# A change to a kernel

A Trainium2 kernel in raw Bass. Each change is traced through the code before it is run; then its result is given, and at the end why.

## The inputs

From the reference program:

~~~python
D_MODEL = 1024
BATCH = 1
SEQ = 512
DEPTH = 1
D_INNER = 2 * D_MODEL
SSD_HEAD_DIM = 64
SSD_HEADS = D_INNER // SSD_HEAD_DIM
SSD_GROUPS = 4
SSD_HEADS_PER_GROUP = SSD_HEADS // SSD_GROUPS
SSD_STATE = 128
CONV_WIDTH = 4
CHUNK = 128
XBC_WIDTH = D_INNER + 2 * SSD_GROUPS * SSD_STATE
DT_MIN = 0.001
DT_MAX = 0.1
POOL_WINDOWS = (2, 4, 8, 16)
POOL_GROUPS = len(POOL_WINDOWS)
POOL_WIDTH = D_MODEL
POOL_GROUP_WIDTH = POOL_WIDTH // POOL_GROUPS
N_BRANCHES = 2
D_FF = 4 * D_MODEL
N_MOD = 6
NORM_EPS = 1e-5
IN_SPLITS = (D_INNER,
             D_INNER + XBC_WIDTH,
             D_INNER + XBC_WIDTH + SSD_HEADS,
             D_INNER + XBC_WIDTH + SSD_HEADS + POOL_WIDTH)
IN_COLS = IN_SPLITS[-1] + N_BRANCHES * D_MODEL
DEPTH_2 = 2
CHUNK_2 = 64
N_META = 16
Q_BLOCK = 128
N_A = max(1, DEPTH_2 // 2)
N_B = DEPTH_2 - N_A
N_HEADS = 8
A_HEAD_DIM = D_MODEL // N_HEADS
A_KV_HEADS = 2
IDX_HEADS = 8
IDX_DIM = 64
TOPK_MAX = 256
A_Q = N_HEADS * A_HEAD_DIM
D_FF_2 = 2816
def setup_inputs(seed=0):
    out = dict(first_inputs(seed))
    for name, value in second_inputs(seed + 1).items():
        if name != "x":
            out[name + "_2"] = value
    return out
def setup_inputs(seed=0):
    import zlib
    import numpy as np
    out = dict(_drawn_inputs(seed))
    spreads = {}
    factors = {'conv_b': 6.65,
     'qn_a_2': 8.0,
     'kn_a_2': 8.0,
     'kn_b_2': 7.225,
     'qn_b_2': 8.0,
     'lam_q1_2': 64.0,
     'lam_k1_2': 64.0,
     'lam_q2_2': 8.0,
     'lam_k2_2': 5.276,
     'conv_b_2': 5.967,
     'subln_b_2': 2.734}
    for name, (base, spread) in spreads.items():
        noise = np.random.default_rng([zlib.crc32(name.encode()), seed]).standard_normal(out[name].shape)
        drawn = base * np.exp(spread * noise) if base else spread * noise
        out[name] = __import__('jax').numpy.asarray(drawn.astype(out[name].dtype))
    for name, factor in factors.items():
        out[name] = (out[name] * factor).astype(out[name].dtype)
    return out
~~~

## The kernel

This version passes the check below. Parts that the changes do not touch are left out, as marked.

~~~python
import math
from contextlib import ExitStack
import numpy as np
import concourse.bass as bass
from concourse import mybir
ALU = mybir.AluOpType
ACT = mybir.ActivationFunctionType
AX_X = mybir.AxisListType.X
F32 = mybir.dt.float32
F32R = mybir.dt.float32r
BF16 = mybir.dt.bfloat16
P = 128
D = 1024
KD = D // P
S = 512
META = 16
T = META + S
TH = T // 2
NT = S // P
BIG = 1e30
REMOVED = -3e38
TOP = 128
D_INNER = 2048
HEADS, HDIM, GROUPS, STATE = 32, 64, 4, 128
HPG = HEADS // GROUPS
GW = HPG * HDIM
XBC = D_INNER + 2 * GROUPS * STATE
NX, NZ = XBC // P, D_INNER // P
COL_Z, COL_XBC, COL_DT = 0, D_INNER, D_INNER + XBC
# ... lines 30 to 37 left out
NF = FF2 // P
# ... lines 39 to 49 left out
PG = -(-NROWS // P)
BASE = 16512
TILE = T * 4
TILE1 = S * 4
A_R = 0
A_HH = A_R + KD * TILE
A_HL = A_HH + KD * TILE
A_RING = A_HL + KD * TILE
A_CONST = A_RING + 6 * 4096
A_MISC = A_CONST + 6464
A_F = A_MISC + 7 * TILE
# ... lines 61 to 82 left out
        self.eng, self.sem, self.n, self.turn = eng, sem, 0, 0
# ... lines 84 to 89 left out
class Linear:
    def __init__(self, plan, groups, src, hi, lo, kts=(8,), cols=P, block1=True, kbase=None):
        self.U0, self.G0 = plan["U"], plan["G"]
        self.groups, self.src, self.hi, self.lo, self.kts, self.cols = groups, src, hi, lo, kts, cols
        self.upg = len(kts)
        self.block1 = block1
        self.kbase = kbase
        self.last = False
        plan["U"] += groups * self.upg
        plan["G"] += groups
def pair_loop(eng, link, lo, hi, body, per=0):
    t0, t1 = lo // 2, hi // 2
    if t1 - t0 > 1:
        with eng.Fori(0, t1 - t0) as r:
            start = link.n if link else 0
            if link:
                link.turn = r * per
            for par in range(2):
                body((r + t0) * 2 + par, r + t0, par)
            if link:
                assert link.n - start == per, (link.n - start, per)
                link.turn = 0
                link.n = start + per * (t1 - t0)
    else:
        for t in range(t0, t1):
            for par in range(2):
                body(2 * t + par, t, par)
    if hi % 2:
        body(hi - 1, hi // 2, 0)
def two_block_program(nc, I, out):
    ctx = ExitStack()
    with ctx:
        sems = {}
        def sem(name):
            if name not in sems:
                sems[name] = ctx.enter_context(nc.semaphore(name))
            return sems[name]
        def at(name, shape, dt, addr):
            return nc.alloc_sbuf_tensor_at(name, shape, dt, offset=BASE + addr)
        PS = ctx.enter_context(nc.psum_tensor("PS", [P, 8, 512], F32))
        def bank(b):
            return PS[:, b, :]
        R = at("resid", [P, KD, T], F32, A_R)
        HH = at("op_hi", [P, KD, T], F32R, A_HH)
        HL = at("op_lo", [P, KD, T], F32R, A_HL)
        wraw = [at(f"w_raw{i}", [P, 8, P], F32, A_RING + i * 4096) for i in range(2)]
        whi = [at(f"w_hi{i}", [P, 8, P], F32R, A_RING + 8192 + i * 4096) for i in range(2)]
        wlo = [at(f"w_lo{i}", [P, 8, P], F32R, A_RING + 16384 + i * 4096) for i in range(2)]
        mats = at("mats", [P, 5, P], F32, A_CONST)
        ident, tri, bdiag, ones = (mats[:, i, :] for i in range(4))
# ... lines 140 to 145 left out
        small = at("small", [P, 64], F32, A_CONST + 3072 + PG * 512 + 512)
# ... lines 147 to 150 left out
        et = [at(f"evac{i}", [P, T], F32, A_MISC + (3 + i) * TILE) for i in range(2)]
        vt = [at(f"norm_v{i}", [P, T], F32, A_MISC + (5 + i) * TILE) for i in range(2)]
        def pcol(name, i=0):
            return PC[:, bass.ds(ROWS[name] + i, 1)]
        F = A_F
        xin = at("x_in", [P, NT, D], F32, F)
        metain = at("meta_in", [META, D], F32, F + 16384)
        prow = at("param_rows", [P, PG, P], F32, F + 20480)
        xbc = at("xbc", [P, NX, S], F32, F)
# ... lines 160 to 167 stand in the diff
        mT = at("mT", [P, HPG, P], F32, A_S + 4096)
        xdt = at("xdt", [P, GW], F32, A_S + 8192)
        xdec = at("xdec", [P, GW], F32, A_S + 10240)
        xsb = at("x_tok", [P, GW], F32, A_S + 12288)
# ... lines 172 to 174 left out
        dtT = at("dtT", [HEADS, 4, S], F32, A_S + 19200)
        dtok = at("dt_tok", [P, 6, NT, HEADS], F32, A_S + 27392)
        wdt = at("dt_decay", [P, NT, HEADS], F32, A_S + 30464)
        dskip = at("d_skip", [P, HEADS], F32, A_S + 30976)
        cst = at("dt_consts", [HEADS, 4], F32, A_S + 31104)
# ... lines 180 to 219 left out
        GH = at("ff2_hi", [P, NF, T], F32R, F)
        GL = at("ff2_lo", [P, NF, T], F32R, F + NF * TILE)
        uu = [at(f"ff2_u{i}", [P, 2 + T], F32, F + 2 * NF * TILE + i * 2144) for i in range(2)]
        cc = [at(f"ff2_c{i}", [P, T], F32, F + 2 * NF * TILE + 4288 + i * TILE) for i in range(2)]
# ... lines 224 to 226 left out
        plan = {"U": 0, "G": 0}
        def wsrc(w, col0, rows=P):
            v = w.rearrange("(k p) n -> p k n", p=P)
            def src(g, t, par, j, kt, cols):
                return v[:, 8 * j:8 * j + kt, bass.ds(g * P + col0, cols)]
            return src
        w_in, w_bs, w_bp, w_out = I["w_in"][0], I["w_branch_ssd"][0], I["w_branch_pool"][0], I["w_out"][0]
# ... lines 234 to 241 left out
        def up2_src(w):
            v = w.rearrange("(k p) n -> p k n", p=P)
            def src(g, t, par, j, kt, cols):
# ... lines 245 to 252 stand in the diff
        L["bs"] = Linear(plan, KD, wsrc(w_bs, 0), YH, YL, kts=(8, 8))
        L["pw"] = Linear(plan, KD, pool_src, HH, HL, kts=(2,), kbase=lambda g: g // 2 * 2)
        L["bp"] = Linear(plan, KD, wsrc(w_bp, 0), PHh, PHl)
        L["out"] = Linear(plan, KD, wsrc(w_out, 0), HH, HL)
        for half in range(2):
# ... lines 258 to 270 left out
        def slot_of(l, t, par, j, ahead=0):
# ... lines 272 to 278 left out
        def acc_view(l, par, rows=P):
# ... lines 280 to 283 left out
        def load(sp, l):
            def body(g, t, par):
                for j, kt in enumerate(l.kts):
                    slot, fills = slot_of(l, t, par, j)
                    sp.wait_ge(sem("w_split"), unit_of(l, t, par, j) + 1)
                    sp.dma_start(wraw[slot][:, 0:kt, 0:l.cols], l.src(g, t, par, j, kt, l.cols)).then_inc(
                        sem(f"w_landed{slot}"), 16)
# ... lines 291 to 295 left out
        def split_hi(act, l, t, par, j):
            slot, fills = slot_of(l, t, par, j, 2)
            act.wait_ge(sem(f"w_landed{slot}"), fills * 16 + 16)
            act.wait_ge(sem("units_done"), unit_of(l, t, par, j) + 1)
            act.activation(whi[slot][:], wraw[slot][:], ACT.Copy).then_inc(sem("w_hi_ready"), 1)
        def split_lo(dve, l, t, par, j):
            slot, _ = slot_of(l, t, par, j, 2)
# ... lines 303 to 309 stand in the diff
                        act.wait_ge(sem("units_done"), unit_of(l, t, par, j) + 1)
                        evac(g, t, par)
                    if split or (par * l.upg + j) < 2 * l.upg - 2:
                        split_hi(act, l, t, par, j)
# ... lines 314 to 324 stand in the diff
                        post(g, t, par)
                    if split or (par * l.upg + j) < 2 * l.upg - 2:
                        split_lo(dve, l, t, par, j)
# ... lines 328 to 334 stand in the diff
        def evacuated(eng, l, t, par):
            eng.wait_ge(sem("evacuated"), t * 2 + (l.G0 + par + 3))
        def products_of(pe, l, t, par, ready=None):
            pe.wait_ge(sem("evacuated"), t * 2 + (l.G0 + par + 1))
            a = acc_of(l, par)
            cols = [(META, S)] if l.block1 else [(0, TH), (TH, TH)]
            if l.hi is not HH and l.block1:
                cols = [(0, S)]
            for j, kt in enumerate(l.kts):
                slot, _ = slot_of(l, t, par, j)
                pe.wait_ge(sem("w_split"), unit_of(l, t, par, j) + 3)
                for k in range(kt):
                    kk = 8 * j + k + (l.kbase(2 * t + par) if l.kbase else 0)
                    if ready:
                        pe.wait_ge(sem(ready[0]), ready[1] + kk + 1)
                    for w, x in ((whi, l.hi), (whi, l.lo), (wlo, l.hi)):
                        for h, (c0, cn) in enumerate(cols):
                            last = pe.matmul(a[0:l.cols, h, 0:cn], w[slot][:, k, 0:l.cols], x[:, kk, c0:c0 + cn],
# ... lines 353 to 366 stand in the diff
                "n6": (None, 5), "n7": (6, 6)}
        def norm_sum(pe, name, c0, count):
            pe.wait_ge(sem("sumsq_ready"), count)
            if c0:
                pe.matmul(bank(6), ones, sacc[:, META:T], start=True, stop=True).then_inc(sem("norm_sum"), 1)
# ... lines 372 to 387 left out
        def norm_rows(dve, link, name, c0, a, b, hi, lo, own):
# ... lines 389 to 402 left out
                dve.wait_ge(sem("norm_ready"), r0)
            value(0)
            for k in range(KD):
                if k + 1 < KD:
                    if k:
                        dve.wait_ge(sem("norm_ready"), r0 + k)
# ... lines 409 to 411 left out
                dve.tensor_tensor(lo[:, k, c0:T], vt[k % 2][:, c0:T], hi[:, k, c0:T].bitcast(F32),
# ... lines 413 to 445 stand in the diff
                    pool.wait_ge(sem("sumsq_ready"), t * 2 + (stats + par + 1))
            pair_loop(pool, link, 0, l.groups, body, 4 if stats is not None else 0)
# ... lines 448 to 487 left out
        def _(sp):
# ... lines 489 to 507 left out
            for name, src in (("qn_b_2", I["qn_b_2"]), ("kn_b_2", I["kn_b_2"].rearrange("(o p) -> o p", o=1))):
                r = ROWS[name]
                for half in range(2):
                    sp.dma_start(prow[r % P:r % P + 1, r // P, half * 64:half * 64 + 64], src).then_inc(
# ... lines 512 to 519 stand in the diff
            sp.dma_start(dskip[:], I["d_skip"].to_broadcast([P, HEADS])).then_inc(sem("small_in"), 16)
            for l in L.values():
                load(sp, l)
            for t in range(NT):
                sp.wait_ge(sem("out_ready"), t + 1)
                sp.dma_start(out[0, t * P:(t + 1) * P, :], otok[:, t, :]).then_inc(sem("out_written"), 16)
            sp.wait_ge(sem("out_written"), 16 * NT)
        @block.gpsimd
        def _(pool):
            link = Link(pool, sem("pool_link"))
            pool.memset(small[:, 0:1], EPS1).then_inc(sem("eps_set"), 1)
            pool.memset(small[:, 1:2], EPS2).then_inc(sem("eps_set"), 1)
            pool.sem_inc(sem("w_split"), 2)
            for b in range(2):
# ... lines 534 to 544 stand in the diff
                r = R[:, k, META:T]
                link(pool.tensor_tensor(sqt[:, META:T], r, r, ALU.mult))
# ... lines 547 to 554 stand in the diff
                    pool.wait_ge(sem("ssd_x"), i + 1)
                    if i == 0:
                        pool.wait_ge(sem("small_in"), 64)
                    dsk = dskip[:, g * HPG:(g + 1) * HPG].unsqueeze(2).to_broadcast([P, HPG, HDIM])
# ... lines 559 to 564 left out
                if 0 <= j < 16:
                    g = j // 4
                    if j % 4 == 0:
                        pool.wait_ge(sem("ssd_yT"), 4 * g + 4)
                        pool.wait_ge(sem("evacuated"), L["z"].G0 + 4 * g + 6)
                        acc = sacc if g % 2 == 0 else vt[0]
# ... lines 571 to 580 left out
            for k in range(KD):
                w = k // 2
                pool.wait_ge(sem("evacuated"), L["u"].G0 + k + 3)
# ... lines 584 to 593 left out
                link(pool.tensor_scalar(src[:, 2 * PAD:UPW], src[:, 2 * PAD:UPW], 0.5 ** (w + 1), None, ALU.mult))
# ... lines 595 to 615 stand in the diff
            resid_add(pool, link, "down1", L["down1"], 16)
            pool.wait_ge(sem("norm_sum"), 3)
            link(pool.memset(sacc[:, :], 0.0))
            for k in range(KD):
                pool.wait_ge(sem("x_normed"), k + 1)
                link(pool.tensor_tensor(sqt[:, :], R[:, k, :], R[:, k, :], ALU.mult))
                pool.tensor_tensor(sacc[:, :], sacc[:, :], sqt[:, :], ALU.add).then_inc(sem("sumsq_ready"), 1)
# ... lines 623 to 635 left out
            pool.wait_ge(sem("evacuated"), L["kw"].G0 + 3)
# ... lines 637 to 649 left out
            for r, name in enumerate(("lam_q1_2", "lam_k1_2", "lam_q2_2", "lam_k2_2")):
                if r == 0:
                    pool.wait_ge(sem("evacuated"), L["qb"].G0 + QH + 2)
                pool.dma_start(lamr[:, r, :], I[name].to_broadcast([P, 64])).then_inc(sem("lam_in"), 16)
            resid_add(pool, link, "ob", L["ob"], 48)
# ... lines 655 to 660 stand in the diff
            act.activation(PC[:, 512:NROWS], bank(5)[:, 0:NROWS - 512], ACT.Copy).then_inc(sem("params"), 1)
            act.wait_ge(sem("params"), 2)
            act.activation(small[:, 8:16], PC[:, ROWS["c"]:ROWS["c"] + 8], ACT.Silu).then_inc(sem("c_ready"), 1)
# ... lines 664 to 667 left out
            act.activation(R[:, :, 0:META], bank(6)[:, 0:KD * META].rearrange("p (k m) -> p k m", k=KD),
                           ACT.Copy).then_inc(sem("meta_turned"), 1)
            for u in range(2):
                act.wait_ge(sem(f"w_landed{u}"), 16)
                act.activation(whi[u][:], wraw[u][:], ACT.Copy).then_inc(sem("w_hi_ready"), 1)
            act.wait_ge(sem("eps_set"), 2)
            norm_root(act, "n0", META, EPS1)
            norm_hi(act, "n0", META, HH)
            def conv_in(g, t, par):
                act.wait_ge(sem("conv_done"), t * 2 + par + 1)
                act.activation(ub[par][:, 4:4 + S], acc_view(L["xbc"], par), ACT.Copy).then_inc(sem("evacuated"), 1)
# ... lines 679 to 685 stand in the diff
                    sem("evacuated"), 1)
            evac_loop(act, L["dt"], dt_in)
            act.wait_ge(sem("evacuated"), L["dt"].G0 + 3)
            act.activation(dtT[:, 1, :], dtT[:, 0, :], ACT.Abs).then_inc(sem("dt_act"), 1)
# ... lines 690 to 707 stand in the diff
                    act.wait_ge(sem("ssd_a"), i + 1)
# ... lines 709 to 729 left out
                act.activation(dst, acc_view(l, g % 2), f).then_inc(sem("evacuated"), 1)
# ... lines 731 to 746 left out
            evac_loop(act, L["gates"], lambda g, t, par: act.activation(
# ... lines 748 to 760 stand in the diff
                if g >= 2:
                    act.wait_ge(sem("pw_ready"), g - 1)
                act.activation(et[g % 2][:, 0:S], acc_view(l, g % 2), ACT.Copy,
                               scale=pcol("pool_scale", g)).then_inc(sem("evacuated"), 1)
                act.wait_ge(sem("evacuated"), l.G0 + g + 3)
# ... lines 766 to 772 stand in the diff
            resid_evac(act, "out", L["out"], 16)
            norm_root(act, "n1", META, EPS1)
            norm_hi(act, "n1", META, HH)
# ... lines 776 to 778 left out
                    act.activation(et[par][:, 0:S], acc_view(l, par), ACT.Relu).then_inc(sem("evacuated"), 1)
                def sq_hi(g, t, par, name=f"up{half}"):
                    act.wait_ge(sem(name + "_sq"), t * 2 + par + 3)
                    act.activation(tile_of(FH, g), vt[par][:, 0:S], ACT.Copy).then_inc(sem(name + "_hi"), 1)
# ... lines 783 to 794 left out
                    sem("evacuated"), 1)
# ... lines 796 to 799 left out
            act.wait_ge(sem("evacuated"), L["kw"].G0 + 3)
# ... lines 801 to 863 left out
            for k in range(KD):
                act.wait_ge(sem("A_o"), len(combosA))
                act.activation(HH[:, k, :], pa[:, k, :], ACT.Copy).then_inc(sem("oA_hi"), 1)
            resid_evac(act, "oa", L["oa"])
            def feed_forward(x, root_name):
                norm_root(act, root_name, 0, EPS2)
# ... lines 870 to 885 stand in the diff
            norm_root(act, "n5", 0, EPS2)
            norm_hi(act, "n5", 0, HH)
# ... lines 888 to 897 left out
            act.wait_ge(sem("evacuated"), L["qb"].G0 + QH + 2)
# ... lines 899 to 935 left out
        def _(pe):
# ... lines 937 to 943 left out
            pe.wait_ge(sem("x_in"), 16)
# ... lines 945 to 950 left out
            pe.wait_ge(sem("meta_in"), 16)
            for k in range(KD):
                last = pe.transpose(bank(6)[:, k * META:(k + 1) * META], metain[:, k * P:(k + 1) * P],
# ... lines 954 to 986 stand in the diff
# ... lines 987 to 1055 left out
            pe.wait_ge(sem("evacuated"), L["down1"].G0 + KD + 2)
# ... lines 1057 to 1079 left out
            pe.wait_ge(sem("evacuated"), L["kw"].G0 + 3)
# ... lines 1081 to 1137 left out
            pe.wait_ge(sem("A_o"), len(combosA))
# ... lines 1139 to 1145 stand in the diff
            for t, (t0, n, _, _) in enumerate(TT):
# ... lines 1147 to 1155 left out
            pe.wait_ge(sem("evacuated"), L["qb"].G0 + QH + 2)
# ... lines 1157 to 1173 left out
            pe.wait_ge(sem("B_o"), len(combosB))
# ... lines 1175 to 1183 stand in the diff
                    last = pe.transpose(PS[:, 4 + 2 * (t % 2) + k // 4, (k % 4) * P:(k % 4 + 1) * P],
                                        R[:, k, META + t * P:META + (t + 1) * P], ident)
                last.then_inc(sem("out_trans"), 1)
        @block.vector
        def _(dve):
            link = Link(dve, sem("dve_link"))
            dve.sem_inc(sem("conv_out"), 2)
            dve.sem_inc(sem("conv_done"), 2)
            dve.wait_ge(sem("mats_in"), 16)
            dve.tensor_copy(identb[:], ident).then_inc(sem("masks"), 1)
            dve.tensor_copy(maskb[:], mats[:, 4, :]).then_inc(sem("masks"), 1)
            for u in range(2):
# ... lines 1196 to 1201 stand in the diff
            r = ROWS["norm_mix_w"]
            dve.scalar_tensor_tensor(aff[:, 0:8], modc[:, 8:16], 1.0, PC[:, r:r + 8], ALU.add, ALU.mult).then_inc(
# ... lines 1204 to 1206 left out
            def conv(g, t, par):
# ... lines 1208 to 1211 left out
                link(dve.tensor_scalar(a[:], u[:, 4:4 + S], pcol("conv_w", 3 * NX + g), pcol("conv_b", g), ALU.mult,
                                       ALU.add))
                for k in (2, 1):
                    link(dve.scalar_tensor_tensor(a[:], u[:, 1 + k:1 + k + S], pcol("conv_w", k * NX + g), a[:],
# ... lines 1216 to 1249 stand in the diff
                if i < 16:
# ... lines 1251 to 1329 left out
                    dve.wait_ge(sem(name + "_hi"), t * 2 + par + 1)
                    dve.tensor_tensor(tile_of(FL, g), vt[par][:, 0:S], tile_of(FH[:].bitcast(F32), g),
                                      ALU.subtract).then_inc(sem(name + "_ready"), 1)
# ... lines 1333 to 1412 left out
            for k in range(KD):
                dve.wait_ge(sem("oA_hi"), k + 1)
                dve.tensor_tensor(HL[:, k, :], pa[:, k, :], HH[:, k, :].bitcast(F32), ALU.subtract).then_inc(
                    sem("oA_ready"), 1)
# ... lines 1417 to 1430 stand in the diff
                    link(dve.tensor_scalar(c[:, :], u[:, 2:2 + T], w(2), pcol("conv_b_2", t + (x * 2 * NF + par * NF)),
# ... lines 1432 to 1446 stand in the diff
            norm_rows(dve, link, "n5", 0, lambda k: pcol("kv_norm_g_2", k), None, HH, HL, True)
            norm_rows(dve, link, "n6", 0, lambda k: pcol("ln_attn_g_2", KD + k), None, QHh, QHl, False)
            post_loop(dve, L["kv"])
# ... lines 1450 to 1452 left out
            for a in range(2):
                ins = dve.tensor_tensor_reduce(lamr[:, 2 * a, :], lamr[:, 2 * a, :], lamr[:, 2 * a + 1, :], 1.0, 0.0,
# ... lines 1455 to 1511 left out
~~~

## The check

Each version is built for the chip and then run in the instruction-level simulator with its race detector on. The run must end, and the outputs must be finite and agree with the reference within bounds. A version can fail by a data race, a semaphore race, a deadlock, NaN or inf, wrong values, a read of memory that it has not written, or a refusal by the build. The simulator fills memory that was never written with NaN and refuses most reads of bytes that still belong to an earlier tile.

## Change 1, to the kernel above

~~~diff
--- before.py
+++ after.py
@@ -160,8 +160,12 @@
         xsT, bT, cT = xbc[:, 0:16, :], xbc[:, 16:20, :], xbc[:, 20:24, :]
         A_Z = F + 49664
         zT = at("z", [P, NZ, S], F32, A_Z)
-        wada = [at(f"w_ada{i}", [P, 8, 512], F32, A_Z + i * 16384) for i in range(2)]
         A_S = A_Z + 32768
+        wada = [at(f"w_ada{i}", [P, 8, 512], F32, a)
+                for i, a in enumerate((A_Z, A_Z + 16384, A_S + 8320, A_HL, F + 24576))]
+        ada_acc = [at(f"ada_acc{i}", [P, 512], F32, A_MISC + (5 + i % 2) * TILE if i < 4 else
+                      A_MISC + 6 * TILE if i == 4 else A_S + 8320 + (i - 5) * 2048 if i < 10 else
+                      A_MISC + (i - 7) * TILE) for i in range(12)]
         ub = [at(f"conv_in{i}", [P, 4 + S], F32, A_S + i * 2080) for i in range(2)]
         ca = [at(f"conv_acc{i}", [P, S], F32, A_S + 4160 + i * 2048) for i in range(2)]
         segb = at("seg", [P, HPG, P], F32, A_S)
@@ -245,8 +249,8 @@
                 return v[:, :, bass.ds(t * P + par * FF2, cols)]
             return src
         L = {}
+        L["dt"] = Linear(plan, 1, wsrc(w_in, COL_DT), HH, HL, cols=HEADS)
         L["xbc"] = Linear(plan, NX, wsrc(w_in, COL_XBC), HH, HL)
-        L["dt"] = Linear(plan, 1, wsrc(w_in, COL_DT), HH, HL, cols=HEADS)
         L["z"] = Linear(plan, NZ, wsrc(w_in, COL_Z), HH, HL)
         L["u"] = Linear(plan, KD, wsrc(w_in, COL_U), HH, HL)
         L["gates"] = Linear(plan, 16, wsrc(w_in, COL_G), HH, HL)
@@ -303,7 +307,7 @@
             dve.wait_ge(sem("w_hi_ready"), unit_of(l, t, par, j) + 3)
             dve.tensor_tensor(wlo[slot][:], wraw[slot][:], whi[slot][:].bitcast(F32), ALU.subtract).then_inc(
                 sem("w_split"), 1)
-        def evac_loop(act, l, evac, after=None, link=None, per=0):
+        def evac_loop(act, l, evac, after=None, link=None, per=0, first=0, between=None):
             def body(g, t, par, split=True):
                 for j in range(l.upg):
                     if j == l.upg - 1:
@@ -314,11 +318,14 @@
                     if j == l.upg - 1 and after:
                         after(g, t, par)
             n = l.groups - (2 if l.last else 0)
-            pair_loop(act, link, 0, n, body, per)
+            for g in range(first):
+                body(g, g // 2, g % 2)
+                between(g)
+            pair_loop(act, link, first, n, body, per)
             if l.last:
                 for par in range(2):
                     body(n + par, n // 2, par, False)
-        def post_loop(dve, l, post=None, link=None, per=0, after=None):
+        def post_loop(dve, l, post=None, link=None, per=0, after=None, first=0, between=None):
             def body(g, t, par, split=True):
                 for j in range(l.upg):
                     if j == l.upg - 1 and post:
@@ -328,7 +335,10 @@
                     if j == l.upg - 1 and after:
                         after(g, t, par)
             n = l.groups - (2 if l.last else 0)
-            pair_loop(dve, link, 0, n, body, per)
+            for g in range(first):
+                body(g, g // 2, g % 2)
+                between(g)
+            pair_loop(dve, link, first, n, body, per)
             if l.last:
                 for par in range(2):
                     body(n + par, n // 2, par, False)
@@ -353,14 +363,17 @@
                                              start=(j == 0 and k == 0 and w is whi and x is l.hi),
                                              stop=(j == l.upg - 1 and k == kt - 1 and w is wlo))
                 last.then_inc(sem("units_done"), 1)
-        def products(pe, l, ready):
+        def products(pe, l, ready, first=2, between=None):
             if ready:
-                ready = ("norm_ready", KD * NORM[ready[:2]][1]) if ready[:2] in NORM else (ready, 0)
-            first = l.groups if l.kbase else min(2, l.groups)
+                if isinstance(ready, str):
+                    ready = ("norm_ready", KD * NORM[ready[:2]][1]) if ready[:2] in NORM else (ready, 0)
+            first = l.groups if l.kbase else min(first, l.groups)
             for g in range(first):
-                products_of(pe, l, g // 2, g % 2, ready)
+                products_of(pe, l, g // 2, g % 2, ready if g < 2 or l.kbase else None)
+                if between:
+                    between(g)
             if l.groups > first:
-                pair_loop(pe, None, 2, l.groups, lambda g, t, par: products_of(pe, l, t, par))
+                pair_loop(pe, None, first, l.groups, lambda g, t, par: products_of(pe, l, t, par))
         def tile_of(buf, g):
             return buf[:, bass.ds(g, 1), :].rearrange("p o n -> p (o n)")
         NORM = {"n0": (0, 0), "n1": (1, 1), "n2": (2, None), "n3": (3, 2), "n4": (4, 3), "n5": (5, 4),
@@ -413,33 +426,43 @@
                                   ALU.subtract).then_inc(sem("norm_ready"), 1)
         def apart(pool):
             pool.wait_ge(sem("eps_set"), 2)
+        def times_c(dve, link, u):
+            w, acc = wada[u], ada_acc[u]
+            dve.wait_ge(sem(f"ada_in{u}"), 16)
+            link(dve.tensor_scalar(acc[:], w[:, 0, :], small[:, 8:9], None, ALU.mult))
+            for k in range(1, KD):
+                ins = dve.scalar_tensor_tensor(acc[:], w[:, k, :], small[:, 8 + k:9 + k], acc[:], ALU.mult, ALU.add)
+                if k < KD - 1:
+                    link(ins)
+                else:
+                    ins.then_inc(sem("ada_acc"), 1)
+        ADDED = {name: KD * n for n, name in enumerate(("bs", "bp", "out", "down0", "down1", "oa", "f0d", "ob", "f1d"))}
         def resid_evac(act, name, l, gate=None):
             c0 = META if l.block1 else 0
             def evac(g, t, par):
-                act.wait_ge(sem(name + "_upd"), t * 2 + par + 1)
+                act.wait_ge(sem("added"), t * 2 + (ADDED[name] + par + 1))
                 dst = et[par][:, c0:T] if l.block1 else halves(et[par][:, :])
                 scale = 1.0 if gate is None else modc[:, bass.ds(g + gate, 1)]
                 act.activation(dst, acc_view(l, par), ACT.Copy, scale=scale).then_inc(sem("evacuated"), 1)
             evac_loop(act, l, evac)
-            act.wait_ge(sem(name + "_upd"), l.groups + 2)
+            act.wait_ge(sem("added"), ADDED[name] + l.groups + 2)
         def resid_add(pool, link, name, l, stats=None):
             c0 = META if l.block1 else 0
             if stats is not None:
                 pool.wait_ge(sem("norm_sum"), stats // KD)
                 pool.wait_ge(sem("gn_sum"), 4)
                 link(pool.memset(sacc[:, c0:T], 0.0))
-            pool.sem_inc(sem(name + "_upd"), 2)
             def body(g, t, par):
                 evacuated(pool, l, t, par)
                 apart(pool)
                 r = R[:, bass.ds(g, 1), c0:T].rearrange("p o n -> p (o n)")
                 e = et[par][:, c0:T]
                 if stats is None:
-                    pool.tensor_tensor(r, r, e, ALU.add).then_inc(sem(name + "_upd"), 1)
+                    pool.tensor_tensor(r, r, e, ALU.add).then_inc(sem("added"), 1)
                 else:
                     link(pool.tensor_tensor(e, r, e, ALU.add))
                     squared = link.mark(pool.tensor_tensor(sqt[:, c0:T], e, e, ALU.mult))
-                    pool.tensor_copy(r, e).then_inc(sem(name + "_upd"), 1)
+                    pool.tensor_copy(r, e).then_inc(sem("added"), 1)
                     pool.wait_ge(link.sem, squared)
                     pool.tensor_tensor(sacc[:, c0:T], sacc[:, c0:T], sqt[:, c0:T], ALU.add).then_inc(
                         sem("sumsq_ready"), 1)
@@ -512,8 +535,6 @@
                         sem("rows_in"), 16)
                     n += 16
             rows_in[0] = n
-            sp.dma_start(xin[:], I["x"][0].rearrange("(t p) d -> p t d", p=P)).then_inc(sem("x_in"), 16)
-            sp.dma_start(metain[:], I["meta_tokens_2"]).then_inc(sem("meta_in"), 16)
             sp.dma_start(inv_count[:], I["const_inv_count"]).then_inc(sem("small_in"), 16)
             sp.dma_start(cst[:, 0:1], I["dt_bias"].rearrange("o h -> h o")).then_inc(sem("small_in"), 16)
             sp.dma_start(cst[:, 1:2], I["a_log"].rearrange("o h -> h o")).then_inc(sem("small_in"), 16)
@@ -534,11 +555,14 @@
                 pool.memset(ub[b][:, 0:4], 0.0).then_inc(sem("conv_pad"), 1)
             link(pool.memset(sacc[:, META:T], 0.0))
             def load_ada(u):
-                if u >= 2:
-                    pool.wait_ge(sem("ada_done"), u - 1)
-                pool.dma_start(wada[u % 2][:], I["w_ada"][0].rearrange("(k p) n -> p k n", p=P)[:, :, u * 512:u * 512 + 512]
-                               ).then_inc(sem(f"ada_in{u % 2}"), 16)
-            for u in range(4):
+                slot = u if u < 5 else (u - 5) % 2
+                if u >= 7:
+                    pool.wait_ge(sem("ada_late"), u - 6)
+                elif u >= 5:
+                    pool.wait_ge(sem("ada_acc"), u - 4)
+                pool.dma_start(wada[slot][:], I["w_ada"][0].rearrange("(k p) n -> p k n", p=P)[:, :, u * 512:u * 512 + 512]
+                               ).then_inc(sem(f"ada_in{slot}"), 16)
+            for u in range(5):
                 load_ada(u)
             for k in range(KD):
                 pool.wait_ge(sem("x_turned"), k + 1)
@@ -547,8 +571,18 @@
                 pool.tensor_tensor(sacc[:, META:T], sacc[:, META:T], sqt[:, META:T], ALU.add).then_inc(
                     sem("sumsq_ready"), 1)
                 pool.wait_ge(sem("sumsq_ready"), k + 1)
-            for u in range(4, 12):
+            for u in range(5, 7):
                 load_ada(u)
+            pool.wait_ge(sem("ada_acc"), 4)
+            for u in range(5, 12):
+                w = wada[(u - 5) % 2]
+                pool.wait_ge(sem(f"ada_in{(u - 5) % 2}"), 16 * ((u - 5) // 2 + 2))
+                link(pool.tensor_tensor(w[:], w[:], small[:, 8:16].unsqueeze(2).to_broadcast([P, KD, 512]), ALU.mult))
+                for half in (4, 2):
+                    link(pool.tensor_tensor(w[:, 0:half, :], w[:, 0:half, :], w[:, half:2 * half, :], ALU.add))
+                pool.tensor_tensor(ada_acc[u][:], w[:, 0, :], w[:, 1, :], ALU.add).then_inc(sem("ada_late"), 1)
+                if u + 2 < 12:
+                    load_ada(u + 2)
             for i in range(24):
                 if i < 16:
                     g, c = STEPS[i]
@@ -595,21 +629,20 @@
                 pool.tensor_tensor(up[:, k, PAD:UPW], src[:, PAD:UPW], up[:, k, PAD:UPW], ALU.subtract).then_inc(
                     sem("pooled"), 1)
                 pool.wait_ge(sem("pooled"), k + 1)
-            pool.sem_inc(sem("bs_upd"), 2)
+            pool.sem_inc(sem("added"), 2)
             def gate_ssd(g, t, par):
                 evacuated(pool, L["bs"], t, par)
                 apart(pool)
                 z = tile_of(zT, g)
-                pool.tensor_tensor(z, z, et[par][:, 0:S], ALU.mult).then_inc(sem("bs_upd"), 1)
+                pool.tensor_tensor(z, z, et[par][:, 0:S], ALU.mult).then_inc(sem("added"), 1)
             pair_loop(pool, None, 0, KD, gate_ssd)
-            pool.sem_inc(sem("bp_upd"), 2)
             def gate_pool(g, t, par):
                 evacuated(pool, L["bp"], t, par)
                 apart(pool)
                 link(pool.tensor_tensor(et[par][:, 0:S], tile_of(zT, g + 8), et[par][:, 0:S], ALU.mult))
                 apart(pool)
                 z = tile_of(zT, g)
-                pool.tensor_tensor(z, z, et[par][:, 0:S], ALU.add).then_inc(sem("bp_upd"), 1)
+                pool.tensor_tensor(z, z, et[par][:, 0:S], ALU.add).then_inc(sem("added"), 1)
             pair_loop(pool, link, 0, KD, gate_pool, 2)
             resid_add(pool, link, "out", L["out"], 8)
             resid_add(pool, link, "down0", L["down0"])
@@ -655,6 +688,8 @@
             resid_add(pool, link, "f1d", L["f1d"])
         @block.scalar
         def _(act):
+            act.dma_start(xin[:], I["x"][0].rearrange("(t p) d -> p t d", p=P)).then_inc(sem("x_in"), 16)
+            act.dma_start(metain[:], I["meta_tokens_2"]).then_inc(sem("meta_in"), 16)
             act.sem_inc(sem("evacuated"), 2)
             act.wait_ge(sem("rows_turned"), 1)
             act.activation(PC[:, 0:512], bank(4), ACT.Copy).then_inc(sem("params"), 1)
@@ -679,7 +714,6 @@
             def conv_silu(g, t, par):
                 act.wait_ge(sem("conv_done"), t * 2 + par + 3)
                 act.activation(tile_of(xbc, g), ca[par][:], ACT.Silu).then_inc(sem("conv_out"), 1)
-            evac_loop(act, L["xbc"], conv_in, conv_silu)
             def dt_in(g, t, par):
                 act.wait_ge(sem("small_in"), 64)
                 act.activation(dtT[:, 0, :], acc_view(L["dt"], par, HEADS), ACT.Identity, bias=cst[:, 0:1]).then_inc(
@@ -690,18 +724,25 @@
             act.activation(cst[:, 2:3], cst[:, 1:2], ACT.Exp).then_inc(sem("dt_act"), 1)
             act.wait_ge(sem("dt_act"), 2)
             act.activation(dtT[:, 1, :], dtT[:, 1, :], ACT.Exp, scale=-1.0).then_inc(sem("dt_act"), 1)
-            act.wait_ge(sem("dt_u"), 1)
-            act.activation(dtT[:, 3, :], dtT[:, 2, :], ACT.Ln).then_inc(sem("dt_act"), 1)
-            act.wait_ge(sem("dt_trans"), 1)
-            act.activation(dtok[:, 0:2, :, :].rearrange("p a t h -> p (a t h)"), bank(6)[:, 0:256], ACT.Copy).then_inc(
-                sem("dt_tok"), 1)
-            act.wait_ge(sem("dt_sums"), 1)
-            act.activation(dtok[:, 2:4, :, :].rearrange("p a t h -> p (a t h)"), bank(7)[:, 0:256], ACT.Copy).then_inc(
-                sem("dt_tok"), 1)
-            act.activation(dtok[:, 4:6, :, :].rearrange("p a t h -> p (a t h)"), bank(7)[:, 0:256], ACT.Exp).then_inc(
-                sem("dt_tok"), 1)
-            act.wait_ge(sem("dt_diff"), 1)
-            act.activation(wdt[:], wdt[:], ACT.Exp).then_inc(sem("dt_tok"), 1)
+            def dt_steps(g):
+                sums = bank(5)[:, 0:256]
+                if g == 1:
+                    act.wait_ge(sem("dt_u"), 1)
+                    act.activation(dtT[:, 3, :], dtT[:, 2, :], ACT.Ln).then_inc(sem("dt_act"), 1)
+                elif g == 4:
+                    act.wait_ge(sem("dt_trans"), 1)
+                    act.activation(dtok[:, 0:2, :, :].rearrange("p a t h -> p (a t h)"), bank(6)[:, 0:256],
+                                   ACT.Copy).then_inc(sem("dt_tok"), 1)
+                elif g == 6:
+                    act.wait_ge(sem("dt_sums"), 1)
+                    act.activation(dtok[:, 2:4, :, :].rearrange("p a t h -> p (a t h)"), sums, ACT.Copy).then_inc(
+                        sem("dt_tok"), 1)
+                    act.activation(dtok[:, 4:6, :, :].rearrange("p a t h -> p (a t h)"), sums, ACT.Exp).then_inc(
+                        sem("dt_tok"), 1)
+                elif g == 7:
+                    act.wait_ge(sem("dt_diff"), 1)
+                    act.activation(wdt[:], wdt[:], ACT.Exp).then_inc(sem("dt_tok"), 1)
+            evac_loop(act, L["xbc"], conv_in, conv_silu, first=8, between=dt_steps)
             for i in range(24):
                 if i < 16:
                     g, c = STEPS[i]
@@ -748,13 +789,13 @@
                 tile_of(zT, g), acc_view(L["gates"], par), ACT.Sigmoid).then_inc(sem("evacuated"), 1))
             def branch_evac(name):
                 def evac(g, t, par):
-                    act.wait_ge(sem(name + "_upd"), t * 2 + par + 1)
+                    act.wait_ge(sem("added"), t * 2 + (ADDED[name] + par + 1))
                     act.activation(et[par][:, 0:S], acc_view(L[name], par), ACT.Copy).then_inc(sem("evacuated"), 1)
                 return evac
             act.wait_ge(sem("pooled"), KD)
             evac_loop(act, L["bs"], branch_evac("bs"), lambda g, t, par: act.activation(
                 tile_of(HH[:, :, META:T], g), tile_of(up[:, :, PAD:UPW], g), ACT.Copy).then_inc(sem("pooled_hi"), 1))
-            act.wait_ge(sem("bs_upd"), KD + 2)
+            act.wait_ge(sem("added"), ADDED["bs"] + KD + 2)
             for g in range(KD):
                 l = L["pw"]
                 act.wait_ge(sem("units_done"), l.U0 + g + 1)
@@ -766,7 +807,7 @@
                 act.activation(PHh[:, g, :], et[g % 2][:, 0:S], ACT.Copy).then_inc(sem("pw_hi"), 1)
                 split_hi(act, l, g // 2, g % 2, 0)
             def mixed_hi(g, t, par):
-                act.wait_ge(sem("bp_upd"), t * 2 + par + 3)
+                act.wait_ge(sem("added"), t * 2 + (ADDED["bp"] + par + 3))
                 act.activation(tile_of(HH[:, :, META:T], g), tile_of(zT, g), ACT.Copy).then_inc(sem("mixed_hi"), 1)
             act.wait_ge(sem("pw_ready"), KD)
             evac_loop(act, L["bp"], branch_evac("bp"), mixed_hi)
@@ -870,16 +911,16 @@
                 norm_hi(act, root_name, 0, HH)
                 l = L[f"f{x}u"]
                 def u_in(g, t, par):
-                    act.wait_ge(sem(f"f{x}_conv"), t * 2 + par + 1)
+                    act.wait_ge(sem("ff_conv"), t * 2 + (2 * NF * x + par + 1))
                     act.activation(halves(uu[par][:, 2:2 + T]), acc_view(l, par), ACT.Copy).then_inc(
                         sem("evacuated"), 1)
                 def gate(g, t, par):
                     if par:
-                        act.wait_ge(sem(f"f{x}_conv"), t * 2 + 3)
-                        act.activation(cc[0][:, :], cc[0][:, :], ACT.Silu).then_inc(sem(f"f{x}_silu"), 1)
-                        act.wait_ge(sem(f"f{x}_v"), t + 1)
-                        act.activation(tile_of(GH, t), cc[1][:, :], ACT.Copy).then_inc(sem(f"f{x}_hi"), 1)
-                act.wait_ge(sem(f"f{x}_pad"), 2)
+                        act.wait_ge(sem("ff_conv"), t * 2 + (2 * NF * x + 3))
+                        act.activation(cc[0][:, :], cc[0][:, :], ACT.Silu).then_inc(sem("ff_silu"), 1)
+                        act.wait_ge(sem("ff_v"), t + (NF * x + 1))
+                        act.activation(tile_of(GH, t), cc[1][:, :], ACT.Copy).then_inc(sem("ff_hi"), 1)
+                act.wait_ge(sem("ff_pad"), 2 * x + 2)
                 evac_loop(act, l, u_in, gate)
                 resid_evac(act, f"f{x}d", L[f"f{x}d"])
             feed_forward(0, "n4")
@@ -954,33 +995,34 @@
                                     ident[0:META, 0:META])
             last.then_inc(sem("meta_trans"), 1)
             def modulation(u):
-                pe.wait_ge(sem(f"ada_in{u % 2}"), 16 * (u // 2 + 1))
+                pe.wait_ge(sem("ada_acc" if u < 5 else "ada_late"), u + 1 if u < 5 else u - 4)
                 for m in range(4):
-                    for k in range(KD):
-                        last = pe.matmul(bank(7)[:, 4 * u + m:4 * u + m + 1], wada[u % 2][:, k, m * P:(m + 1) * P],
-                                         small[:, 8 + k:9 + k], start=(k == 0), stop=(k == KD - 1))
+                    last = pe.matmul(bank(7)[:, 4 * u + m:4 * u + m + 1], ada_acc[u][:, m * P:(m + 1) * P],
+                                     ones[:, 0:1], start=True, stop=True)
                 last.then_inc(sem("ada_done"), 1)
-            pe.wait_ge(sem("c_ready"), 1)
-            for u in range(4):
-                modulation(u)
             pe.wait_ge(sem("meta_turned"), 1)
             pe.wait_ge(sem("x_turned"), KD)
             norm_sum(pe, "n0", META, 8)
-            products(pe, L["xbc"], "n0_ready")
+            for u in range(4):
+                modulation(u)
+            products(pe, L["dt"], "n0_ready")
+            def dt_steps(g):
+                a_tok = dtok[:, 1, :, :].rearrange("p t h -> p (t h)")
+                if g == 4:
+                    pe.wait_ge(sem("dt_done"), 1)
+                    for a in range(2):
+                        for t in range(NT):
+                            last = pe.transpose(bank(6)[:, (a * NT + t) * HEADS:(a * NT + t + 1) * HEADS],
+                                                dtT[:, a, t * P:(t + 1) * P], ident[0:HEADS, 0:HEADS])
+                    last.then_inc(sem("dt_trans"), 1)
+                elif g == 5:
+                    pe.wait_ge(sem("dt_tok"), 1)
+                    pe.matmul(bank(5)[:, 0:P], tri, a_tok, start=True, stop=True)
+                    pe.matmul(bank(5)[:, P:2 * P], ones, a_tok, start=True, stop=True).then_inc(sem("dt_sums"), 1)
+            products(pe, L["xbc"], None, 6, dt_steps)
             for u in range(4, 12):
                 modulation(u)
-            products(pe, L["dt"], "n0_ready")
-            pe.wait_ge(sem("dt_done"), 1)
-            for a in range(2):
-                for t in range(NT):
-                    last = pe.transpose(bank(6)[:, (a * NT + t) * HEADS:(a * NT + t + 1) * HEADS],
-                                        dtT[:, a, t * P:(t + 1) * P], ident[0:HEADS, 0:HEADS])
-            last.then_inc(sem("dt_trans"), 1)
-            pe.wait_ge(sem("dt_tok"), 1)
             pe.wait_ge(sem("mod_ready"), 2)
-            a_tok = dtok[:, 1, :, :].rearrange("p t h -> p (t h)")
-            pe.matmul(bank(7)[:, 0:P], tri, a_tok, start=True, stop=True)
-            pe.matmul(bank(7)[:, P:2 * P], ones, a_tok, start=True, stop=True).then_inc(sem("dt_sums"), 1)
             pe.wait_ge(sem("dt_tok"), 4)
             pe.wait_ge(sem("conv_out"), NX + 2)
             pe.wait_ge(sem("masks"), 2)
@@ -1139,7 +1181,7 @@
             products(pe, L["oa"], "oA_ready")
             norm_sum(pe, "n4", 0, 40)
             products(pe, L["f0u"], "n4_ready")
-            products(pe, L["f0d"], "f0_ready")
+            products(pe, L["f0d"], ("ff_ready", 0))
             norm_sum(pe, "n5", 0, 48)
             products(pe, L["kv"], "n5_ready")
             pe.wait_ge(sem("evacuated"), L["kv"].G0 + 16 + 2)
@@ -1175,9 +1217,9 @@
             products(pe, L["ob"], "oB_ready")
             norm_sum(pe, "n7", 0, 56)
             products(pe, L["f1u"], "n7_ready")
-            products(pe, L["f1d"], "f1_ready")
+            products(pe, L["f1d"], ("ff_ready", NF))
             for t in range(NT):
-                pe.wait_ge(sem("f1d_upd"), KD + 2)
+                pe.wait_ge(sem("added"), ADDED["f1d"] + KD + 2)
                 if t >= 2:
                     pe.wait_ge(sem("out_ready"), t - 1)
                 for k in range(KD):
@@ -1196,6 +1238,11 @@
                 dve.wait_ge(sem("w_hi_ready"), u + 1)
                 dve.tensor_tensor(wlo[u][:], wraw[u][:], whi[u][:].bitcast(F32), ALU.subtract).then_inc(
                     sem("w_split"), 1)
+            dve.wait_ge(sem("c_ready"), 1)
+            for u in range(4):
+                if u >= 2:
+                    dve.wait_ge(sem("ada_done"), u - 1)
+                times_c(dve, link, u)
             dve.wait_ge(sem("params"), 2)
             dve.wait_ge(sem("ada_done"), 4)
             link(dve.tensor_tensor(modc[:, 0:16], bank(7)[:, 0:16], PC[:, 0:16], ALU.add))
@@ -1216,34 +1263,42 @@
                                                   ALU.mult, ALU.add))
                 dve.scalar_tensor_tensor(a[:], u[:, 1:1 + S], pcol("conv_w", g), a[:], ALU.mult,
                                          ALU.add).then_inc(sem("conv_done"), 1)
-            post_loop(dve, L["xbc"], conv, link, 6)
+            post_loop(dve, L["dt"])
+            evacuated(dve, L["dt"], 0, 0)
+            v, y, u, l = (dtT[:, j, :] for j in range(4))
+            e = vt[0][0:HEADS, 0:S]
+            def dt_steps(g):
+                if g == 0:
+                    dve.wait_ge(sem("dt_act"), 3)
+                    dve.tensor_scalar(u, y, 1.0, None, ALU.add).then_inc(sem("dt_u"), 1)
+                    times_c(dve, link, 4)
+                elif g == 2:
+                    dve.wait_ge(sem("dt_act"), 4)
+                    link(dve.tensor_scalar(u, u, 1.0, None, ALU.subtract))
+                    link(dve.tensor_scalar(e, u, 0.0, None, ALU.is_equal))
+                    link(dve.tensor_scalar(u, u, 1e-30, None, ALU.max))
+                    link(dve.reciprocal(u, u))
+                elif g == 3:
+                    link(dve.tensor_tensor(l, l, y, ALU.mult))
+                    link(dve.tensor_tensor(l, l, u, ALU.mult))
+                    link(dve.tensor_tensor(e, e, y, ALU.mult))
+                    link(dve.tensor_tensor(l, l, e, ALU.add))
+                    link(dve.tensor_scalar(v, v, 0.0, None, ALU.max))
+                    link(dve.tensor_tensor(v, v, l, ALU.add))
+                    dve.tensor_scalar(y, v, cst[:, 2:3], -1.0, ALU.mult, ALU.mult).then_inc(sem("dt_done"), 1)
+                elif g == 6:
+                    dve.wait_ge(sem("dt_tok"), 3)
+                    dve.tensor_tensor(wdt[:], dtok[:, 3, :, :], dtok[:, 2, :, :], ALU.subtract).then_inc(
+                        sem("dt_diff"), 1)
+                elif g == 7:
+                    dve.wait_ge(sem("dt_tok"), 4)
+                    link(dve.tensor_tensor(wdt[:], wdt[:], dtok[:, 0, :, :], ALU.mult))
+            post_loop(dve, L["xbc"], conv, link, 6, first=8, between=dt_steps)
             dve.wait_ge(sem("ada_done"), 12)
             link(dve.tensor_tensor(modc[:, 16:48], bank(7)[:, 16:48], PC[:, 16:48], ALU.add))
             r = ROWS["norm_mlp_w"]
             dve.scalar_tensor_tensor(aff[:, 8:16], modc[:, 32:40], 1.0, PC[:, r:r + 8], ALU.add, ALU.mult).then_inc(
                 sem("mod_ready"), 1)
-            post_loop(dve, L["dt"])
-            evacuated(dve, L["dt"], 0, 0)
-            v, y, u, l = (dtT[:, j, :] for j in range(4))
-            e = vt[0][0:HEADS, 0:S]
-            dve.wait_ge(sem("dt_act"), 3)
-            dve.tensor_scalar(u, y, 1.0, None, ALU.add).then_inc(sem("dt_u"), 1)
-            dve.wait_ge(sem("dt_act"), 4)
-            link(dve.tensor_scalar(u, u, 1.0, None, ALU.subtract))
-            link(dve.tensor_scalar(e, u, 0.0, None, ALU.is_equal))
-            link(dve.tensor_scalar(u, u, 1e-30, None, ALU.max))
-            link(dve.reciprocal(u, u))
-            link(dve.tensor_tensor(l, l, y, ALU.mult))
-            link(dve.tensor_tensor(l, l, u, ALU.mult))
-            link(dve.tensor_tensor(e, e, y, ALU.mult))
-            link(dve.tensor_tensor(l, l, e, ALU.add))
-            link(dve.tensor_scalar(v, v, 0.0, None, ALU.max))
-            link(dve.tensor_tensor(v, v, l, ALU.add))
-            dve.tensor_scalar(y, v, cst[:, 2:3], -1.0, ALU.mult, ALU.mult).then_inc(sem("dt_done"), 1)
-            dve.wait_ge(sem("dt_tok"), 3)
-            dve.tensor_tensor(wdt[:], dtok[:, 3, :, :], dtok[:, 2, :, :], ALU.subtract).then_inc(sem("dt_diff"), 1)
-            dve.wait_ge(sem("dt_tok"), 4)
-            link(dve.tensor_tensor(wdt[:], wdt[:], dtok[:, 0, :, :], ALU.mult))
             def by_head(ap):
                 return ap.rearrange("p (h d) -> p h d", h=HPG)
             for i in range(24):
@@ -1417,14 +1472,15 @@
             post_loop(dve, L["oa"])
             def feed_forward(x, name):
                 for b in range(2):
-                    dve.memset(uu[b][:, 0:2], 0.0).then_inc(sem(f"f{x}_pad"), 1)
-                dve.sem_inc(sem(f"f{x}_conv"), 2)
+                    dve.memset(uu[b][:, 0:2], 0.0).then_inc(sem("ff_pad"), 1)
+                if not x:
+                    dve.sem_inc(sem("ff_conv"), 2)
                 norm_rows(dve, link, name, 0, lambda k: pcol("ln_ffn_g_2", x * KD + k), None, HH, HL, True)
                 l = L[f"f{x}u"]
                 def conv2(g, t, par):
                     evacuated(dve, l, t, par)
                     if not par:
-                        dve.wait_ge(sem(f"f{x}_pad"), 2)
+                        dve.wait_ge(sem("ff_pad"), 2 * x + 2)
                     u, c = uu[par], cc[par]
                     def w(k):
                         return pcol("conv_w_2", t + ((x * 3 + k) * 2 * NF + par * NF))
@@ -1432,15 +1488,15 @@
                                            ALU.mult, ALU.add))
                     link(dve.scalar_tensor_tensor(c[:, :], u[:, 1:1 + T], w(1), c[:, :], ALU.mult, ALU.add))
                     dve.scalar_tensor_tensor(c[:, :], u[:, 0:T], w(0), c[:, :], ALU.mult, ALU.add).then_inc(
-                        sem(f"f{x}_conv"), 1)
+                        sem("ff_conv"), 1)
                 def gated(g, t, par):
                     if par:
-                        dve.wait_ge(sem(f"f{x}_silu"), t + 1)
-                        dve.wait_ge(sem(f"f{x}_conv"), t * 2 + 4)
-                        dve.tensor_tensor(cc[1][:, :], cc[0][:, :], cc[1][:, :], ALU.mult).then_inc(sem(f"f{x}_v"), 1)
-                        dve.wait_ge(sem(f"f{x}_hi"), t + 1)
+                        dve.wait_ge(sem("ff_silu"), t + (NF * x + 1))
+                        dve.wait_ge(sem("ff_conv"), t * 2 + (2 * NF * x + 4))
+                        dve.tensor_tensor(cc[1][:, :], cc[0][:, :], cc[1][:, :], ALU.mult).then_inc(sem("ff_v"), 1)
+                        dve.wait_ge(sem("ff_hi"), t + (NF * x + 1))
                         dve.tensor_tensor(tile_of(GL, t), cc[1][:, :], tile_of(GH[:].bitcast(F32), t),
-                                          ALU.subtract).then_inc(sem(f"f{x}_ready"), 1)
+                                          ALU.subtract).then_inc(sem("ff_ready"), 1)
                 post_loop(dve, l, conv2, link, 4, after=gated)
                 post_loop(dve, L[f"f{x}d"])
             feed_forward(0, "n4")
~~~

### Trace

1. Hunks in order.
 - `wada` grows from two to five [P,8,512] buffers; twelve `ada_acc` tiles are placed in scratch.
 - `L["dt"]` (one group, `cols=HEADS`) moves ahead of `L["xbc"]`, so U0/G0 become 0 for dt and 1 for xbc.
 - `evac_loop`, `post_loop` and `products` gain `first` and `between`.
 - `times_c` is new on Vector; semaphores `added` and `ff_*` replace the per-layer ones; `ada_acc` and `ada_late` are new.
 - The `xin`/`metain` DMAs move to the Scalar queue.
 - Pool scales units 5..11; PE sums `ada_acc` against `ones` into bank 7.
 - The dt chain is spread over xbc groups 0..7, and its sums move from bank 7 to bank 5.

2. Placement of `wada`. Each is 16384 bytes. Slot 2 covers A_S+8320..24704, past `ca` (ends A_S+8256) but over `dtT` (from A_S+19200). Slot 3 lies in HL. Slot 4 covers F+24576..40960, which is xbc tiles 12..19; `prow` starts at F+20480 and is at most 4096 bytes, since the `bank(5)[:, 0:NROWS - 512]` copy keeps NROWS within 1024. Can dt or the norm overwrite slots 2 or 3 while they are read? Vector's `dve.wait_ge(sem("ada_done"), 4)` comes before `norm_rows` n0, and dt's product needs that norm. Slot 4 is read by `times_c(dve, link, 4)` at g=0; xbc tile 12 is written after `conv_done` of group 12, far later in Vector's program. Vector's linked instructions and the dt waits lie between. No overlap is live.

3. `ada_acc` placement. Units 0..3 alternate between `vt[0]` and `vt[1]`; unit 2 waits for `ada_done` 1 and unit 3 for 2, so reuse follows PE's read. Unit 4 uses `vt[1]` after the norm, while `e` uses `vt[0]`. Units 5..9 occupy A_S+8320..18560, below `dtT`; Pool's `pool.wait_ge(sem("ada_acc"), 4)` puts them after slot 2 was consumed. Units 10 and 11 use `et`. Vector waits for `ada_done` 12 before the scan loop. Other first writers in that loop are partly unprinted.

4. Loads and counts. Slot 0 carries u=0,5,7,9,11 and must show 16,32,48,64,80; `16 * ((u - 5) // 2 + 2)` gives 32 at 5, 48 at 7, 80 at 11. Slot 1: 32 at 6, 48 at 8, 64 at 10. Reload 5 waits for `ada_acc` 1, reload 6 for 2, reload 7 for `ada_late` 1, reload 11 for 5. Each follows the last reader. PE's wait for u=11 is `ada_late` 7, and Pool gives seven increments. The halving (8 to 4 to 2 to 1) is linked, and one matmul against `ones[:, 0:1]` sums the partitions. The sum is right.

5. Start-up waits. The first five loads wait for nothing. Pool forms the squares, PE's `norm_sum` precedes `modulation(0)`, Vector's unit 2 waits for that. Scalar produces `c_ready` with no wait on these. The DMAs for `x` start on Scalar with no earlier dependency. No cycle shows.

6. dt chain. Scalar at g=1 waits for Vector's g=0; Vector g=2 waits for Scalar's g=1 (`dt_act` 4); PE g=4 waits for Vector g=3; Scalar g=4 follows PE g=4; PE g=5 waits for `dt_tok` 1; Scalar g=6 follows `dt_sums`; Vector g=6 needs `dt_tok` 3, which Scalar g=6 provides; Scalar g=7 needs `dt_diff`; Vector g=7 needs 4. Each step relies on an earlier or equal group on another engine, so this ends.

7. Loop bounds. `products` runs 0..5 and then `pair_loop` from 6; `evac_loop` and `post_loop` run 0..7 and then from 8. All even, with 24 groups covered. Odd G0 is not new: previously z began at 25, after 24 plus 1, and `gates` began odd too.

8. `added`. Starting at 2, `bs` is 0..8, `bp` 8..16, `out` 16..24 and so on in program order; the last wait is 64+8+2=74 with nine groups of eight plus two, so it is met. `ff_conv` for x=1 waits for 2·NF+1 upward, and the start value 2 is added only once. `ff_ready` with base NF matches.

9. Weight ring after the reordering. Unit 0 is now dt. `load` does `sp.dma_start(wraw[slot][:, 0:kt, 0:l.cols], ...)` with `cols=HEADS`, 32. So only columns 0..31 of each k row are written in the first ring slot. The start-up split is `act.activation(whi[u][:], wraw[u][:], ACT.Copy)` for u in 0,1, over all 128 columns. Who wrote columns 32..127 of that slot? Before the change unit 0 was an xbc group with 128 columns, and dt at unit 24 found old full tiles beneath. Now nothing precedes it: unit 2 refills the slot only after `sem("w_split")` passes a value that needs the split itself.

10. Could another printed write cover those bytes? `wraw` starts at A_RING, between HL's end (A_HL + KD·TILE) and A_CONST. `wada[3]` ends 512 bytes before HL's end, so it does not reach. Pool's opening memsets touch `small`, `ub` and `sacc`. Vector's opening writes are `identb`, `maskb`, then `wlo`. No printed line fills `wraw[0]`. Lines 664 to 667 on Scalar are left out, but lie between `c_ready` and the meta copy; PE's `x_turned` wait points there to the turning of x.

11. What the read gives. 8·96 fp32 values per partition are unwritten, hence NaN. Scalar copies them to `whi[0]`, and Vector's `dve.tensor_tensor(wlo[u][:], wraw[u][:], whi[u][:].bitcast(F32), ...)` reads them again. The matmuls take `w[slot][:, k, 0:l.cols]`, 32 columns, so the values would not reach the output. The offence is the read itself, on every schedule.

12. Weighing. Steps 2 to 8 leave no certain fault. Step 9 is certain from the printed lines and comes early, before any product. It is expected to be reported as a read of memory never written; a NaN report from the same instruction is the near alternative, and only a lenient simulator would let it pass.

Verdict before the run: it reads memory that it has not written, or goes out of bounds (chance of passing: 10 in 100).

### Result

The version read memory that it had not written, or went out of bounds.

~~~text
RuntimeError: Attempt to read data for sbuf tensor w_raw0_52 (id: 9) accessed memory that's partially uninitialized
~~~

## Trying a fix

Step 9 found it: `w_raw0_52` is `wraw[0]`, of which the `dt` load fills 32 of 128 columns, while both start-up splits read all 128. Each split must read only the loaded `HEADS` columns of slot 0; no product of `dt` takes others.

~~~diff
--- before.py
+++ after.py
@@ -705,5 +705,6 @@
             for u in range(2):
                 act.wait_ge(sem(f"w_landed{u}"), 16)
-                act.activation(whi[u][:], wraw[u][:], ACT.Copy).then_inc(sem("w_hi_ready"), 1)
+                n = P if u else HEADS
+                act.activation(whi[u][:, :, 0:n], wraw[u][:, :, 0:n], ACT.Copy).then_inc(sem("w_hi_ready"), 1)
             act.wait_ge(sem("eps_set"), 2)
             norm_root(act, "n0", META, EPS1)
@@ -1237,5 +1238,6 @@
             for u in range(2):
                 dve.wait_ge(sem("w_hi_ready"), u + 1)
-                dve.tensor_tensor(wlo[u][:], wraw[u][:], whi[u][:].bitcast(F32), ALU.subtract).then_inc(
+                n = P if u else HEADS
+                dve.tensor_tensor(wlo[u][:, :, 0:n], wraw[u][:, :, 0:n], whi[u][:, :, 0:n].bitcast(F32), ALU.subtract).then_inc(
                     sem("w_split"), 1)
             dve.wait_ge(sem("c_ready"), 1)
~~~

Both start-up splits now read only bytes that the first load wrote, and the `dt` matmuls use exactly those 32 columns. Unit 2 is an `xbc` group that loads slot 0 in full before its own full split, so no later reader meets the gap. Every semaphore count stays. The main risk is a second fault behind this early one, in scratch placement or bank use that rests on left-out lines; the printed orderings look sound. Chance of passing: 75 in 100.

The patched version passed the check.

The run confirms that narrowing both splits suffices; it was not run on a chip. The patch cures the fault: neither split reads unwritten bytes now, and it adds no wait and gives up no part of the change. Filling the other columns of `wraw[0]` first, with the split waiting for that fill, should also serve; it was not run. That unit 2 refills slot 0 is inferred, since `slot_of` is left out. Neither hunk was tested alone.

## Why change 1 failed

The deciding rule, no read of memory never written, comes from the check and the message. Before the change an xbc tile of 128 columns was the first user of the slot, and dt came after 24 units had filled the ring, so a full-tile split always found written bytes.

On a chip (not run) the code shows stale values copied into columns that no dt product reads, so only the checker objects.

The trace in hindsight. The forecast was right. Step 9 decided it, and step 11 recounts correctly what the read covers and why no product takes it. Step 2 assumed where n0's `norm_rows` call stands, step 3 left part of the scan loop open, and step 10 rested on left-out Scalar lines. The message settles the doubt of step 10: nothing else had filled all the rest of that tile. The patched version keeps the placements, the `added` and `ff_*` counts and the dt chain of steps 2 to 8, so the check found no fault there.

To carry over. When a change makes a narrower load the first user of a ring slot, check whether later full-tile operations on that slot relied on bytes left by an earlier, wider load.
